# A change to a kernel

A Trainium2 kernel in raw Bass. Each change is traced through the code before it is run; then its result is given, and at the end why.

## The inputs

From the reference program:

~~~python
D_MODEL = 1024
BATCH = 1
SEQ = 512
DEPTH = 1
MIX_WIDTH = D_MODEL
ATT_WIDTH = MIX_WIDTH // 2
GMLP_WIDTH = MIX_WIDTH - ATT_WIDTH
ATT_HEAD_DIM = 64
N_ATT_HEADS = ATT_WIDTH // ATT_HEAD_DIM
N_GMLP_GROUPS = 8
GMLP_GROUP_DIM = GMLP_WIDTH // N_GMLP_GROUPS
CHUNK = 128
Q_BLOCK = 128
D_FF = 2816
CONV_WIDTH = 3
EPS = 1e-6
Q_END = ATT_WIDTH
K_END = 2 * ATT_WIDTH
V_END = 3 * ATT_WIDTH
U_END = V_END + GMLP_WIDTH
G_END = U_END + GMLP_WIDTH
IN_COLS = G_END + N_ATT_HEADS
CHUNK_2 = 64
LEFT_CHUNKS = 8
BAND = (LEFT_CHUNKS + 1) * CHUNK_2
MLA_HEADS = 8
MLA_Q_RANK = 256
MLA_KV_RANK = 128
MLA_NOPE = 64
MLA_ROPE = 32
MLA_QK = MLA_NOPE + MLA_ROPE
MLA_V = 64
ROPE_THETA = 10000.0
CA_HEADS = 8
CA_HEAD_DIM = 64
REL_CLIP = 128
D_MIX = MLA_HEADS * MLA_V + CA_HEADS * CA_HEAD_DIM
D_IN = MLA_Q_RANK + MLA_KV_RANK + MLA_ROPE + 3 * CA_HEADS * CA_HEAD_DIM
N_MOD = 6
NEG_INF = -1e30
_drawn_inputs = setup_inputs
def setup_inputs(seed=0):
    out = dict(first_inputs(seed))
    for name, value in second_inputs(seed + 1).items():
        if name != "x":
            out[name + "_2"] = value
    return out
def setup_inputs(seed=0):
    import zlib
    import numpy as np
    out = dict(_drawn_inputs(seed))
    spreads = {}
    factors = {'norm_mix_g': 3.442,
     'gmlp_norm_g': 8.0,
     'norm_ffn_g': 4.451,
     'conv_b': 8.0,
     'g_attn_norm_2': 6.946,
     'g_q_latent_2': 8.0,
     'g_kv_latent_2': 5.34,
     'g_mla_q_2': 8.0,
     'g_mla_k_2': 8.0,
     'g_ca_q_2': 8.0,
     'g_ca_k_2': 8.0,
     'conv_b_2': 17.98,
     'g_mlp_norm_2': 6.337}
    for name, (base, spread) in spreads.items():
        noise = np.random.default_rng([zlib.crc32(name.encode()), seed]).standard_normal(out[name].shape)
        drawn = base * np.exp(spread * noise) if base else spread * noise
        out[name] = __import__('jax').numpy.asarray(drawn.astype(out[name].dtype))
    for name, factor in factors.items():
        out[name] = (out[name] * factor).astype(out[name].dtype)
    return out
~~~

## The kernel

This version passes the check below. Parts that the changes do not touch are left out, as marked.

~~~python
from contextlib import ExitStack
import numpy as np
import concourse.bass as bass
from concourse import mybir
ALU = mybir.AluOpType
ACT = mybir.ActivationFunctionType
F32 = mybir.dt.float32
F32R = mybir.dt.float32r
BF16 = mybir.dt.bfloat16
I32 = mybir.dt.int32
AX_X = mybir.AxisListType.X
P = 128
D = 1024
T = 512
KD = D // P
TB = T // P
HEADS = 8
HD = 64
PAIRS = HEADS // 2
# ... lines 20 to 36 left out
H = T // 2
ROW_PAD = 248
SMALL_PAD = 128
STREAM1 = [("ua", 1), ("vg", 2), ("ub", 1), ("f", 1), ("v", 2), ("qk", PAIRS), ("out", KD // 2), ("up", KF)]
STREAM2 = [("kvr", 1), ("ql", 1), ("cqk", PAIRS), ("cv", 2), ("mq", 1), ("mkv", 1), ("out", KD // 2), ("up", KF)]
# ... lines 42 to 67 left out
def build(nc, xT, cols_in, stream1, down1, stream2, down2, ada, c_row, w_spatial_T, b_spatial_rows, positions, rel_rows, outT):
    ctx = ExitStack()
    with ctx:
        def sem(name):
            return ctx.enter_context(nc.semaphore(name))
        def sb(name, shape, dt=F32, scope=ctx):
            return scope.enter_context(nc.sbuf_tensor(name, shape, dt))
# ... lines 75 to 98 left out
        scratch = [sb(f"scratch{s}", [P, T]) for s in range(4)]
        ss_acc = sb("ss_acc", [P, T])
        ss_final = sb("ss_final", [P, T])
        trig_room = ada_raw[:, :, :].rearrange("p k c -> p (k c)")
        q_trig, k_trig, ang, turn = [trig_room[:, T * b:T * b + T] for b in range(4)]
        pos_i = turn.bitcast(I32)
        def col(name, j=0):
            return cols[:, bass.ds(COLS[name][0] + j, 1)]
        def col_at(name, a, b):
            c = COLS[name][0]
            return cols[a:b, c:c + 1]
        with ExitStack() as s:
            acth = sb("acth", [P, KF, T], F32R, s)
            actl = sb("actl", [P, KF, T], F32R, s)
        with ExitStack() as s:
            v1 = sb("v1", [P, TB, 512], F32, s)
            u_sb = sb("u_sb", [P, 4, T], F32, s)
            q1 = sb("q1", [P, PAIRS, T], F32, s)
            k1 = sb("k1", [P, PAIRS, T], F32, s)
            dec_q = sb("dec_q", [P, T], F32R, s)
# ... lines 119 to 125 stand in the diff
            wsT = sb("wsT", [P, HEADS, P], F32, s)
            bsp = sb("bsp", [P, 4, P], F32, s)
            vsum = sb("vsum", [P, TB * HEADS], F32, s)
            vrs = sb("vrs", [P, TB * HEADS], F32, s)
            neg_max1 = sb("neg_max1", [P, 32], F32, s)
            row_sum1 = sb("row_sum1", [P, 32], F32, s)
            ident1 = sb("ident1", [P, P], F32, s)
            ident_b1 = sb("ident_b1", [P, P], BF16, s)
            causal_b = sb("causal_b", [P, P], BF16, s)
            sb("to_row1", [P, SMALL_PAD], F32, s)
            with ExitStack() as s2:
                vg = sb("vg", [P, TB, 512], F32, s2)
            with ExitStack() as s2:
                ol = sb("ol", [P, PAIRS, T], F32R, s2)
        with ExitStack() as s:
            qlh = sb("qlh", [P, 2, T], F32R, s)
            qll = sb("qll", [P, 2, T], F32R, s)
            kvh = sb("kvh", [P, T], F32R, s)
# ... lines 144 to 150 stand in the diff
            ident2 = sb("ident2", [P, P], F32, s)
            ident_b2 = sb("ident_b2", [P, P], BF16, s)
            flip = sb("flip", [P, P], F32, s)
            flip_r = sb("flip_r", [P, P], F32R, s)
            ones96 = sb("ones96", [P, P], F32, s)
            ones64 = sb("ones64", [P, P], F32, s)
            chunk_b = sb("chunk_b", [P, P], BF16, s)
            sb("to_row2", [P, SMALL_PAD], F32, s)
            sq2 = [sb(f"sq2{b}", [P, T], F32, s) for b in range(2)]
            sqk = [sb(f"sqk{b}", [P, T], F32, s) for b in range(2)]
            with ExitStack() as s2:
                cq = sb("cq", [P, PAIRS, T], F32, s2)
                ck = sb("ck", [P, PAIRS, T], F32, s2)
                rel = [sb(f"rel{b}", [P, T], F32, s2) for b in range(2)]
                rel_h = [sb(f"rel_h{b}", [P, T], F32R, s2) for b in range(4)]
                rel_l = [sb(f"rel_l{b}", [P, T], F32R, s2) for b in range(4)]
            with ExitStack() as s2:
                mq = sb("mq", [P, HEADS, T], F32, s2)
                mk = sb("mk", [P, HEADS, T], F32, s2)
        landed = [sem(f"landed{s}") for s in range(2)]
# ... lines 171 to 213 left out
        mixing.mm, mixing.bias, mixing.done = sems("mixing", "mm", "bias", "done")
        att = Stage()
        att.qk, att.max, att.exp, att.rinv, att.norm, att.pt, att.ptc, att.pv = sems("att", "qk", "max", "exp", "rinv", "norm", "pt", "ptc", "pv")
# ... lines 217 to 227 left out
        lat = Stage()
        lat.hi, lat.lo = sems("lat", "hi", "lo")
        P1 = {"u": [1, 2, 8, 9], "vg0": 3, "vg": [4, 5, 6, 7], "f": 10, "v0": 11, "v": [12, 13, 14, 15],
              "q": [16, 18, 20, 22], "k": [17, 19, 21, 23]}
        P2 = {"kv": 1, "rope": 2, "ql": [3, 4], "q": [5, 7, 9, 11], "k": [6, 8, 10, 12], "v0": 13, "v": [14, 15, 16, 17],
              "mq": [18 + 2 * x for x in range(HEADS)], "mk": [19 + 2 * x for x in range(HEADS)], "mv": [34, 35, 36, 37]}
        V2_BANKS = bank[4:6] + bank[0:2]
        MV_BANKS = bank[4:6] + bank[2:4]
        JOB_KV, JOB_QL = 0, 1
        def job_c(p, which):
            return 2 + 2 * p + which
        def job_m(hd, which):
            return 2 + 2 * PAIRS + 2 * hd + which
        N_SQ = {}
        for x in range(2 + 2 * PAIRS + 2 * HEADS):
            N_SQ[x] = x + 1 + (x >= JOB_QL)
        def c_bank(p):
            return (6, 4, 0)[p % 3]
        def m_bank(hd):
# ... lines 247 to 254 stand in the diff
        MIX_BANKS = [bank[4], bank[7], bank[5], bank[6]]
        FIRST_OUT = bank[2:4]
        OUT_BANKS = bank[3:7]
        PIECES = [(KD - 2, 0, OUT_BANKS[2]), (KD - 1, 0, OUT_BANKS[3]), (KD - 2, 1, OUT_BANKS[0]), (KD - 1, 1, OUT_BANKS[1])]
        WHOLE = KD - 2
        DOWN_PIECES = [bank[5], bank[7]]
        def unit(a, step):
            return a * STEPS + step
        def width(step):
            return P * (step % TB + 1)
        def scores_banks(a, V):
            if a == 0:
                return [bank[(2 * V + e) % 3] for e in range(2)]
            return [bank[b] for b in ((2, 3), (0, 1))[V % 2]]
        def head_tiles(a, p):
            if a == 0:
                return oh[:, p, :], ol[:, p, :]
            k = (None, 4, 0)[a] + p
            return xh[:, k, :], xl[:, k, :]
# ... lines 274 to 329 left out
        def _(pool):
# ... lines 331 to 366 left out
            def constant(ins):
                nonlocal made
                made += 1
                ins.then_inc(setup2, 1)
# ... lines 371 to 389 left out
            def rel_parts(hd):
                source, high, low = rel[hd % 2], rel_h[hd % 4], rel_l[hd % 4]
                pool.wait_ge(rel_landed[hd % 2], 32 * (hd // 2 + 1))
                if hd >= 4:
                    pool.wait_ge(att.qk, 2 * unit(1, TB * (hd // 2 - 1)))
# ... lines 395 to 406 left out
        def _(act):
# ... lines 408 to 419 left out
            def split_quarter(n, x, used, value):
# ... lines 421 to 424 left out
                ins = act.activation(wh[m % 2][:, w * x:w * x + w], raw[m % 2][:, w * x:w * x + w], ACT.Copy)
                if x == 3:
                    ins.then_inc(hi_done, 1)
# ... lines 428 to 433 left out
            def rsqrt(out, mean_of, width, eps, done, count, times=1):
                act.activation(out, mean_of, ACT.Ln, bias=eps[:, :], scale=float(times * times) / width).then_inc(done, 1)
                act.wait_ge(done, count + 1)
                act.activation(out, out, ACT.Exp, scale=-0.5).then_inc(done, 1)
# ... lines 438 to 440 left out
            def norm_high(norm, eps, shift=None, aside=()):
                for x in range(2 * KD):
# ... lines 443 to 445 left out
                    if x == KD - 1:
                        norm_rsqrt(norm, 1, eps)
                    act.wait_ge(norm.tmp, x + 1)
                    if shift is None:
                        act.activation(xh[:, k, half(j)], norm_tile(x), ACT.Copy).then_inc(norm.hi, 1)
                    else:
                        act.activation(xh[:, k, half(j)], norm_tile(x), ACT.Identity, bias=mod[:, shift, k:k + 1]).then_inc(norm.hi, 1)
            def heads_high(a, p):
                act.wait_ge(att.pv, unit(a, TB * (p + 1)))
                act.activation(head_tiles(a, p)[0], HEADS_BANKS[p % 2][:, :], ACT.Copy).then_inc(heads.hi, 1)
            def attend(a, prob, probT, neg_max, row_sum, col0, beside=None):
                for step in range(STEPS + LAG):
                    if beside is not None:
                        beside(step)
                    if TURN_LAG <= step < STEPS + TURN_LAG:
                        V, w = unit(a, step - TURN_LAG), width(step - TURN_LAG)
                        act.wait_ge(att.pt, V + 1)
                        if V >= 2:
                            act.wait_ge(att.pv, V - 1)
# ... lines 465 to 476 stand in the diff
                heads_high(a, PAIRS - 1)
            def piece(res, norm, x):
                m, j, _ = PIECES[x]
                square(norm, m, res.h, WHOLE + x + 1, WHOLE + x + 1, half(j))
            def residual_out(res, norm, base):
                for c in range(KD // 2):
                    if c < KD // 2 - 1:
                        for m in (2 * c, 2 * c + 1):
                            square(norm, m, res.h, m + 1, m + 1)
                        split_next(base + c, res.mm, 2 * c + 2)
                piece(res, norm, 0)
                piece(res, norm, 1)
                norm_rsqrt(norm, 0, eps_c)
                piece(res, norm, 2)
            def after_out(res, norm, base):
                return {3: lambda: piece(res, norm, 3)} | quarters(base + KD // 2 - 1, res.mm, WHOLE + len(PIECES))
            def residual_down(res, norm, base, aside=None):
                def tile(m, base, i=None):
                    for e in range(2):
# ... lines 496 to 506 left out
            def up(L, base):
                act.preload_act_table(ACT.Silu)
                with act.Fori(0, KF // 2) as i:
                    def start(r):
                        act.wait_ge(L.mm, i * 4 + (r + 1))
                        act.activation(scratch[r][:, :], bank[r][:, :], ACT.Identity, bias=col(L.b, i * 4 + r),
# ... lines 513 to 543 left out
            act.activation(csil[:, :], c_raw, ACT.Exp, scale=-1.0).then_inc(csil_done, 1)
            act.wait_ge(csil_done, 1)
            act.activation(csil[:, :], csil[:, :], ACT.Ln, bias=ones[:, 0:1]).then_inc(csil_done, 1)
            act.wait_ge(csil_done, 2)
            act.activation(csil[:, :], csil[:, :], ACT.Exp, scale=-1.0).then_inc(csil_done, 1)
# ... lines 549 to 566 left out
            act.activation(lf[0][:, :], bank[4][:, :], ACT.Abs, bias=col("b_forget")).then_inc(forget.act, 1)
            act.wait_ge(forget.act, 1)
            act.activation(lf[0][:, :], lf[0][:, :], ACT.Exp, scale=-1.0).then_inc(forget.act, 1)
            act.wait_ge(forget.act, 2)
            act.activation(lf[0][:, :], lf[0][:, :], ACT.Ln, bias=ones[:, 0:1]).then_inc(forget.act, 1)
# ... lines 572 to 580 left out
            def beside(step):
                p, x = step // TB + 1, step % TB
                if p < PAIRS and x == 1:
                    queries(p)
                if p < PAIRS and x == 3:
                    split_next(7 + p, p1.mm, P1["k"][p])
                t = step - (STEPS - TB - 1)
                if 0 <= t < 4:
                    act.wait_ge(p1.mm, P1["k"][PAIRS - 1])
                    act.wait_ge(mixing.done, t + 1)
                    act.activation(xh[:, 4 + t, :], scratch[t][:, :], ACT.Copy).then_inc(mix.hi, 1)
            attend(0, prob1, probT1, neg_max1, row_sum1, 0, beside)
# ... lines 593 to 595 left out
            def sines():
# ... lines 597 to 599 left out
                act.activation(q_trig[64:96, :], turn[64:96, :], ACT.Sin, bias=halfpi_c[64:96, :], scale=-1.0).then_inc(trig.act, 1)
                act.activation(k_trig[0:64, :], turn[0:64, :], ACT.Sin, bias=halfpi_c[0:64, :], scale=-1.0).then_inc(trig.act, 1)
# ... lines 602 to 627 left out
            def head_root(job, width, ss_bank, times=1):
# ... lines 629 to 632 left out
                act.activation(r[:, :], ss_bank[:, :], ACT.Ln, bias=(eps_c if times == 1 else eps64_c)[:, :],
                               scale=float(times * times) / width).then_inc(head.root, 1)
                act.wait_ge(head.root, job + 1)
                act.activation(r[:, :], r[:, :], ACT.Exp, scale=-0.5).then_inc(head.rstd, 1)
# ... lines 637 to 652 left out
            for p in range(PAIRS + 1):
                if p < PAIRS:
# ... lines 655 to 674 left out
            attend(1, prob2, probT2, neg_max2, row_sum2, 0, next_chunk)
# ... lines 676 to 691 left out
            attend(2, prob2, probT2, neg_max2, row_sum2, 2 * STEPS, next_chunks)
# ... lines 693 to 697 left out
        def _(dve):
            def ada_sum(a):
                dve.wait_ge(ada_landed, a * 16 + 16)
                if isinstance(a, int) and a < ADA_EARLY:
                    dve.tensor_tensor(ada_raw[:, :, :], ada_raw[:, :, :],
                                      csil[:, :].rearrange("p (e k) -> p e k", e=1).broadcast_to([P, ADA_TILES, D]),
                                      ALU.mult).then_inc(ada_scaled, 1)
                    dve.wait_ge(ada_scaled, a + 1)
                else:
                    dve.wait_ge(csil_moved, 2)
                    for e, c in enumerate(CSIL_HALVES):
                        part = ada_raw[:, :, T * e:T * e + T]
                        dve.tensor_tensor(part, part, c[:, :].rearrange("p (e k) -> p e k", e=1).broadcast_to([P, ADA_TILES, T]),
                                          ALU.mult).then_inc(ada_scaled, 1)
# ... lines 712 to 719 left out
            def norm_tiles(norm, scale, shift=None, aside=None):
                for x in range(2 * KD + 1):
                    if x == 3 and aside is not None:
                        aside()
                    if x < 2 * KD:
# ... lines 725 to 729 left out
                        dve.scalar_tensor_tensor(norm_tile(x), h[:, k, half(j)], scale(k), scratch[1][:, half(j)], ALU.mult, ALU.mult).then_inc(norm.tmp, 1)
# ... lines 731 to 738 left out
            def add_residual(res, m, b, value, gain, tokens=slice(0, T)):
# ... lines 740 to 742 left out
                else:
                    dve.scalar_tensor_tensor(h[:, m, tokens], b[:, tokens], mod[:, gain, bass.ds(m, 1)], h[:, m, tokens], ALU.mult, ALU.add).then_inc(res.h, 1)
# ... lines 745 to 764 left out
            def add_weighted(n, m, norm, tokens=slice(0, T)):
                dve.wait_ge(weighted_acc, n + 1)
                dve.wait_ge(norm.sq, n + 1)
                dve.scalar_tensor_tensor(ss_acc[:, tokens], scratch[0][:, tokens], final_w[:, bass.ds(m, 1)], ss_acc[:, tokens],
                                         ALU.mult, ALU.add).then_inc(weighted_acc, 1)
# ... lines 770 to 787 left out
            def up(L, ada_too):
                def four_tiles(i, ada_chunks):
                    def conv(r):
                        for tap in (1, 0):
# ... lines 792 to 796 left out
                            dve.scalar_tensor_tensor(scratch[r][:, d:T], bank[r][:, 0:T - d], col(L.w, i * 12 + (3 * r + tap)),
                                                     scratch[r][:, d:T], ALU.mult, ALU.add).then_inc(L.tap if tap else L.conv, 1)
                    def gated(r):
                        dve.wait_ge(L.conv, i * 4 + (r + 1))
                        dve.wait_ge(L.silu, i * 2 + (r - 1))
                        dve.tensor_tensor(scratch[r][:, :], scratch[r][:, :], scratch[r - 2][:, :], ALU.mult).then_inc(L.gated, 1)
                    def low(r):
                        dve.wait_ge(L.hi, i * 2 + (r - 1))
                        dve.tensor_tensor(actl[:, i * 2 + (r - 2), :], scratch[r][:, :], acth[:, i * 2 + (r - 2), :].bitcast(F32), ALU.subtract).then_inc(L.lo, 1)
                    if ada_chunks > 0:
                        ada_sum(i * 2 + 3)
                    conv(0)
                    conv(1)
                    if ada_chunks > 1:
                        ada_sum(i * 2 + 4)
                    conv(2)
                    gated(2)
                    conv(3)
                    gated(3)
                    low(2)
                    low(3)
                with dve.Fori(0, KF // 2 - 1) as i:
                    four_tiles(i, 2 if ada_too else 0)
                four_tiles(KF // 2 - 1, 1 if ada_too else 0)
            def heads_low(a, p):
                high, low = head_tiles(a, p)
                dve.wait_ge(heads.hi, PAIRS * a + p + 1)
                dve.tensor_tensor(low, HEADS_BANKS[p % 2][:, :], high.bitcast(F32), ALU.subtract).then_inc(heads.lo, 1)
            def attend(a, prob, neg_max, row_sum, col0, before=None, beside=None):
                for step in range(STEPS + NORM_LAG):
                    if step < STEPS:
                        if before is not None:
                            before(step)
                        V, w, c = unit(a, step), width(step), col0 + 2 * step
                        if a == 0:
                            for e in range(2):
                                dve.wait_ge(att.qk, 2 * V + e + 1)
                                dve.tensor_reduce(neg_max[:, c + e:c + e + 1], scores_banks(a, V)[e][:, 0:w], AX_X, ALU.max, negate=True).then_inc(att.max, 1)
                        else:
                            b = (2, 0)[V % 2]
                            dve.wait_ge(att.qk, 2 * V + 2)
                            dve.tensor_reduce(neg_max[:, c:c + 2], psum[:, b:b + 2, 0:w], AX_X, ALU.max, negate=True).then_inc(att.max, 2)
                        if beside is not None:
                            beside(step)
                    if step >= NORM_LAG:
                        v = step - NORM_LAG
                        V, w, c = unit(a, v), width(v), col0 + 2 * v
# ... lines 844 to 851 stand in the diff
            def mix_low(e0, count, tile0, source):
                for e in range(count):
                    dve.wait_ge(mix.hi, e0 + e + 1)
                    dve.tensor_tensor(xl[:, tile0 + e, :], source(e)[:, :], xh[:, tile0 + e, :].bitcast(F32), ALU.subtract).then_inc(mix.lo, 1)
            zero(norm_mix, ss_acc)
            def input_sums(j):
                for n in range(KD * j, KD * j + KD):
                    dve.wait_ge(norm_mix.acc, n + 1)
                    dve.wait_ge(norm_mix.sq, n + 1)
                    dve.tensor_tensor(ss_acc[:, half(j)], ss_acc[:, half(j)], sq_room(n), ALU.add).then_inc(norm_mix.acc, 1)
            input_sums(0)
            dve.wait_ge(cols_landed, 16)
            norm_tiles(norm_mix, lambda k: col("mix_g", k), None, lambda: input_sums(1))
            dve.wait_ge(csil_done, 3)
            dve.tensor_tensor(csil[:, :], csil[:, :], c_raw, ALU.mult).then_inc(csil_done, 1)
            dve.wait_ge(csil_done, 4)
            ada_sum(0)
            for t in range(TB):
                dve.wait_ge(p1.act, 3 + t)
                dve.tensor_tensor(scratch[2 + t % 2][:, :], vg[:, t, :], vg[:, t, :], ALU.mult).then_inc(gate.sq, 1)
# ... lines 872 to 881 left out
            dve.tensor_tensor_scan(dec_all[:, :], scratch[0][:, :], lf[1][:, :], 0.0, ALU.mult, ALU.add).then_inc(forget.dve, 1)
# ... lines 883 to 885 left out
            dve.tensor_scalar(dec_all[0:32, :], dec_q[0:32, :].bitcast(F32), -1.0, None, ALU.mult).then_inc(decay.dve, 1)
            dve.tensor_scalar(dec_all[32:64, :], lf[0][32:64, :], -1.0, None, ALU.mult).then_inc(decay.dve, 1)
# ... lines 888 to 890 left out
            dve.tensor_scalar(dec_q[0:64, :], dec_all[0:64, :], 0.0, 1.0, ALU.mult, ALU.add).then_inc(decay.dve, 1)
            dve.wait_ge(decay.dve, 6)
            dve.wait_ge(gate.rstd, 2)
            for t in range(TB):
                groups = vg[:, t, :].rearrange("p (g d) -> p g d", g=HEADS)
                dve.tensor_tensor(groups, groups,
                                  vrs[:, HEADS * t:HEADS * t + HEADS].rearrange("p (g c) -> p g c", c=1).broadcast_to([P, HEADS, HD]),
                                  ALU.mult).then_inc(gate.done, 1)
# ... lines 899 to 902 left out
            for t in range(4):
                dve.wait_ge(mixing.mm, t + 1)
                dve.scalar_tensor_tensor(scratch[t][:, :].rearrange("p (n i) -> p n i", n=TB), MIX_BANKS[t][:, :].rearrange("p (n i) -> p n i", n=TB),
                                         col("gmlp_g", t), bsp[:, t:t + 1, :].broadcast_to([P, TB, P]), ALU.mult, ALU.add).then_inc(mixing.bias, 1)
                dve.wait_ge(mixing.bias, t + 1)
                dve.tensor_tensor(scratch[t][:, :], scratch[t][:, :], u_sb[:, t, :], ALU.mult).then_inc(mixing.done, 1)
# ... lines 909 to 912 left out
            def decay_head(hd):
                if hd < HEADS:
                    dve.tensor_scalar(dec_k[hd % 4][:, :], dec_all[:, :], col("head_row", hd), None, ALU.mult).then_inc(decay.head, 1)
            decay_head(0)
            decay_head(1)
            def next_keys(step):
                p = step // TB + 1
                if p < PAIRS and step % TB == 3:
                    keys(p)
            def beside(step):
                if step % TB < 2:
                    decay_head(2 * (step // TB) + 2 + step % TB)
                t = step - (STEPS - TB)
                if 0 <= t < 4:
                    mix_low(t, 1, 4 + t, lambda e: scratch[t])
            attend(0, prob1, neg_max1, row_sum1, 0, next_keys, beside)
# ... lines 929 to 936 left out
            for j, g in enumerate(("attn2_g", "mlp2_g")):
                a = COLS[g][0]
                dve.scalar_tensor_tensor(modA[:, j, :], mod[:, 3 * j + 1, :], 1.0, cols[:, a:a + KD], ALU.add, ALU.mult).then_inc(mod_done, 1)
            a = COLS["final_g"][0]
            gains = cols[:, a:a + KD]
            dve.tensor_tensor(final_w[:, :], gains, gains, ALU.mult).then_inc(mod_done, 1)
            dve.wait_ge(mod_done, 4)
            dve.tensor_scalar(final_w[:, :], final_w[:, :], EPS, None, ALU.add).then_inc(mod_done, 1)
            dve.tensor_tensor(modA[:, 0, :], modA[:, 0, :], gains, ALU.mult).then_inc(mod_done, 1)
# ... lines 946 to 950 left out
            steps = [
                lambda: dve.tensor_copy(ang, pos_i),
                lambda: dve.tensor_scalar(ang, ang, col("inv_freq"), None, ALU.mult),
                lambda: dve.tensor_scalar(turn, ang, float(0.5 / np.pi), TURNS, ALU.mult, ALU.add),
                lambda: dve.tensor_scalar(turn, turn, -TURNS, None, ALU.add),
                lambda: dve.scalar_tensor_tensor(ang, turn, -C1, ang, ALU.mult, ALU.add),
                lambda: dve.scalar_tensor_tensor(ang, turn, -C2, ang, ALU.mult, ALU.add),
                lambda: dve.scalar_tensor_tensor(ang, turn, -C3, ang, ALU.mult, ALU.add),
# ... lines 959 to 964 left out
            def trig_rows():
                dve.wait_ge(trig.act, 5)
                dve.wait_ge(trig.dve, 9)
                dve.tensor_scalar(q_trig, q_trig, col("mq_g"), col("q_sign"), ALU.mult, ALU.mult).then_inc(trig.row, 1)
                dve.tensor_scalar(k_trig, k_trig, col("mkr_g"), col("k_sign"), ALU.mult, ALU.mult).then_inc(trig.row, 1)
# ... lines 970 to 973 left out
            dve.tensor_tensor(k_rope[64:P, :], bank[1][64:P, :], k_trig[64:P, :], ALU.mult).then_inc(rope.dve, 1)
            dve.tensor_tensor(turn[64:P, :], bank[1][0:64, :], k_trig[0:64, :], ALU.mult).then_inc(rope.dve, 1)
# ... lines 976 to 981 left out
            dve.scalar_tensor_tensor(r[:, :], bank[0][:, :], col("kvl_g"), r[:, :], ALU.mult, ALU.mult).then_inc(head.pre, 1)
            r = head_rstd(JOB_QL)
            for t in range(2):
                dve.scalar_tensor_tensor(scratch[2 + t][:, :], bank[2 + t][:, :], col("ql_g", t), r[:, :], ALU.mult, ALU.mult).then_inc(head.pre, 1)
# ... lines 986 to 991 left out
            for k in range(KD):
                dve.scalar_tensor_tensor(h[:, k, :], h[:, k, :], col("final_g", k), ss_acc[:, :], ALU.mult, ALU.mult).then_inc(norm_final.tmp, 1)
            for p in range(PAIRS):
                for which, (out, g) in enumerate(((cq, "cq_g"), (ck, "ck_g"))):
                    r = head_rstd(job_c(p, which))
                    dve.scalar_tensor_tensor(out[:, p, :], bank[c_bank(p) + which][:, :], col(g), r[:, :], ALU.mult, ALU.mult).then_inc(head.done, 1)
# ... lines 998 to 1000 left out
            attend(1, prob2, neg_max2, row_sum2, 0)
# ... lines 1002 to 1004 left out
            for hd in range(HEADS):
# ... lines 1006 to 1010 left out
                dve.tensor_tensor(mq[:, hd, :], tile[:, :], q_trig, ALU.mult).then_inc(head.pre, 1)
                dve.wait_ge(head.pre, 4 + 2 * hd)
                dve.tensor_tensor(mq[:, hd, :], mq[:, hd, :], r[:, :], ALU.mult).then_inc(head.done, 1)
                tile = bank[m_bank(hd) + 1]
                r = head_rstd(job_m(hd, 1))
                dve.scalar_tensor_tensor(mk[0:64, hd, :], tile[0:64, :], col_at("mk_g", 0, 64), r[0:64, :], ALU.mult, ALU.mult).then_inc(head.pre, 1)
                dve.tensor_tensor(mk[64:P, hd, :], k_rope[64:P, :], r[64:P, :], ALU.mult).then_inc(head.done, 1)
            attend(2, prob2, neg_max2, row_sum2, 2 * STEPS)
# ... lines 1019 to 1024 left out
        def _(pe):
            def split_product(out, lhs, rhs, first, last):
                for n, (a, b) in enumerate(((0, 0), (0, 1), (1, 0))):
                    ins = pe.matmul(out, lhs[a], rhs[b], start=first and n == 0, stop=last and n == 2)
                return ins
# ... lines 1030 to 1033 left out
            def features_tile(out, slot, e, tokens=slice(0, T), inputs=inputs):
                for k in range(KD):
                    a = PAIR_COLS * k + P * e
                    ins = split_product(out[:, tokens], weights(slot, a, a + P), inputs(k, tokens.start, tokens.stop), k == 0, k == KD - 1)
                return ins
            def normed_pair(banks, slot, mm, norm, aside):
                for j in range(2):
                    for k in range(KD):
# ... lines 1042 to 1044 left out
                        for e in range(2):
                            a = PAIR_COLS * k + P * e
                            ins = split_product(banks[e][:, half(j)], weights(slot, a, a + P), inputs(k, H * j, H * j + H), k == 0, k == KD - 1)
                            if j == 1 and k == KD - 1:
                                ins.then_inc(mm, 1)
            def tokens_tiles(banks, order, slots, n0, mm, ready=None):
                for c in range(2):
                    pe.wait_ge(lo_done, n0 + c + 1)
                    for t in order:
                        if c == 0 and ready is not None:
                            ready(t)
                        for kk in range(4):
                            k = 4 * c + kk
                            ins = split_product(banks[t][:, :], inputs(k, P * t, P * t + P), weights(slots[c], 512 * kk, 512 * kk + 512),
                                                k == 0, k == KD - 1)
                        if c == 1 or t == order[-1]:
                            ins.then_inc(mm, 1)
            def norm_sum(norm, j, acc, count):
                pe.wait_ge(acc, count)
                pe.matmul(SS_BANKS[j][:, half(j)], ones[:, :], ss_acc[:, half(j)], start=True, stop=True).then_inc(norm.ss, 1)
            def attend(a, ready, scores, bias, v, prob, probT, ident, beside=None):
                for step in range(STEPS + LAG):
                    if step < STEPS:
# ... lines 1068 to 1078 stand in the diff
                    if beside is not None:
                        beside(step)
                    if TURN_LAG <= step < STEPS + TURN_LAG:
                        V, i = unit(a, step - TURN_LAG), (step - TURN_LAG) % TB
                        pe.wait_ge(att.norm, 2 * V + 2)
                        if V >= 1:
# ... lines 1085 to 1091 stand in the diff
                        pe.wait_ge(att.ptc, V + 1)
                        if p >= 2 and i == 0:
                            pe.wait_ge(heads.lo, PAIRS * a + p - 1)
                        for j in range(i + 1):
                            for e in range(2):
                                r, c = HD * e, HD * (2 * p + e)
                                ins = pe.matmul(HEADS_BANKS[p % 2][r:r + HD, P * i:P * i + P], v[:, j, c:c + HD],
                                                probT[V % 2][:, e, P * j:P * j + P], start=j == 0, stop=j == i)
                        ins.then_inc(att.pv, 1)
            def mixed(a, k, t0=0, t1=T):
                if k >= PAIRS:
                    return inputs(k, t0, t1)
                high, low = head_tiles(a, k)
                return high[:, t0:t1], low[:, t0:t1]
            def first_out(base, a, k):
                for e in range(2):
                    c = PAIR_COLS * k + P * e
                    ins = split_product(FIRST_OUT[e][:, :], weights(base % 2, c, c + P), mixed(a, k), k == PAIRS, k == PAIRS - 1)
                return ins
            def out_begins(base, a, step):
                if step < STEPS:
                    return
                if step == STEPS:
                    pe.wait_ge(lo_done, base + 1)
                    if a == 0:
                        pe.wait_ge(mix.lo, 4)
# ... lines 1118 to 1125 stand in the diff
                    ins = first_out(base, a, k)
                    if k == PAIRS - 1:
                        ins.then_inc(res.mm, 2)
                def inputs(k, t0, t1):
                    return mixed(a, k, t0, t1)
                for m in range(2, WHOLE):
                    n = base + m // 2
                    if m % 2 == 0:
                        pe.wait_ge(lo_done, n + 1)
                    if m >= 4:
                        pe.wait_ge(res.h, m - 2)
                    features_tile(OUT_BANKS[m % 4], n % 2, m % 2, inputs=inputs).then_inc(res.mm, 1)
                n = base + WHOLE // 2
                pe.wait_ge(lo_done, n + 1)
                for x, (m, j, b) in enumerate(PIECES):
                    pe.wait_ge(res.h, WHOLE - 3 + x)
                    if x == 3:
                        norm_sum(norm, 0, norm.acc, WHOLE + 3)
                    features_tile(b, n % 2, m % 2, half(j), inputs).then_inc(res.mm, 1)
            def residual_down(L, res, base, norm):
                def two_tiles(i, first=False):
                    m0, c0 = (0, base) if first else (2, base + 4)
                    for r in range(2):
                        for e in range(2):
# ... lines 1150 to 1153 left out
                            for kk in range(KF // 2):
# ... lines 1155 to 1157 left out
                                ins = split_product(bank[4 + r][:, :], weights(slot, P * kk, P * kk + P), (acth[:, k, :], actl[:, k, :]),
                                                    k == 0, k == KF - 1)
                            ins.then_inc(res.mm, 1)
# ... lines 1161 to 1168 left out
                for m, j, e in ((KD - 2, None, 0), (KD - 2, None, 1), (KD - 1, 1, 0), (KD - 1, 0, 0), (KD - 1, 0, 1), (KD - 1, 1, 1)):
# ... lines 1170 to 1176 left out
                    for kk in range(KF // 2):
# ... lines 1178 to 1180 left out
                        ins = split_product(out[:, tokens], weights(n % 2, P * kk, P * kk + P), (acth[:, k, tokens], actl[:, k, tokens]),
                                            k == 0, k == KF - 1)
                    if (j, e) != (1, 0):
                        ins.then_inc(res.mm, 1)
# ... lines 1185 to 1227 left out
            for t in range(4):
                for c in range(TB):
                    for g in (2 * t, 2 * t + 1):
                        a = HD * (g % 2)
                        ins = pe.matmul(MIX_BANKS[t][a:a + HD, P * c:P * c + P], vg[:, c, HD * g:HD * g + HD], wsT[:, g, :], start=True, stop=True)
                ins.then_inc(mixing.mm, 1)
# ... lines 1234 to 1238 left out
            def next_pair(quarter):
                p, e, k0 = quarter // 4 + 1, quarter % 4 // 2, 4 * (quarter % 2)
                if p >= PAIRS:
# ... lines 1242 to 1246 left out
                elif k0 == 0:
                    pe.wait_ge(p1.act, 9 + p)
                for k in range(k0, k0 + 4):
                    a = PAIR_COLS * k + P * e
                    ins = split_product(NEXT_BANK[:, :], weights(n % 2, a, a + P), inputs(k), k == 0, k == KD - 1)
                    if k == KD - 1:
                        ins.then_inc(p1.mm, 1)
# ... lines 1254 to 1273 left out
            attend(0, forgetting_ready, forgetting, decays, v1, prob1, probT1, ident1, beside)
# ... lines 1275 to 1278 left out
            def head_sum(job, out, ones_of, squares):
                pe.wait_ge(head.sq, N_SQ[job])
                for n, sq in enumerate(squares):
                    ins = pe.matmul(out[:, :], ones_of[:, :], sq[:, :], start=n == 0, stop=n == len(squares) - 1)
                ins.then_inc(head.ss, 1)
# ... lines 1284 to 1300 left out
            for p in range(PAIRS):
                n = BASE2["cqk"] + p
                pe.wait_ge(lo_done, n + 1)
                for which in range(2):
                    if p == 0 and which == 0:
                        pe.wait_ge(norm_final.rstd, 1)
                    elif p == 1:
                        pe.wait_ge(head.root, which + 1)
                    elif p == 2:
                        pe.wait_ge(lat.lo, 3)
                        pe.wait_ge(rope.dve, 2)
                    elif p == 3:
# ... lines 1313 to 1319 left out
            def pairs_taken(t):
                if t == 2:
                    pair_sums(PAIRS - 1)
# ... lines 1323 to 1325 left out
            def chunked_ready(step):
                if step == 0:
                    pe.wait_ge(head.root, job_c(PAIRS - 1, 1) + 1)
                if step == 1:
                    pe.wait_ge(head.done, 2 * PAIRS)
                    pe.wait_ge(p2.dve, TB)
            def chunked(p, i, e, out, w):
                pe.matmul(out[:, 0:w], cq[rows(e), p, P * i:P * i + P], ck[rows(e), p, 0:w], start=True, stop=False)
            def relative(p, i, e, out, w):
                hd = 2 * p + e
                if i == 0:
                    pe.wait_ge(rel_low, hd + 1)
                pe.matmul(out[:, 0:w], flip_r[:, :], rel_h[hd % 4][:, T - w:T], start=False, stop=False)
                return pe.matmul(out[:, 0:w], flip_r[:, :], rel_l[hd % 4][:, T - w:T], start=False, stop=True)
            nq, nk = BASE2["mq"], BASE2["mkv"]
            def mla_head(hd):
                if hd == 0:
                    pe.wait_ge(lo_done, nk + 1)
                    pe.wait_ge(att.exp, 2 * unit(1, STEPS - 1))
                if hd == 1:
                    pe.wait_ge(att.exp, 2 * unit(1, STEPS))
                if hd >= 3:
                    pe.wait_ge(head.done, 2 * PAIRS + 2 * (hd - 2))
                for k in range(2):
                    a = 1024 * k + P * hd
                    ins = split_product(bank[m_bank(hd)][:, :], weights(nq % 2, a, a + P), (qlh[:, k, :], qll[:, k, :]), k == 0, k == 1)
# ... lines 1352 to 1359 stand in the diff
                split_product(MV_BANKS[t][:, :], (kvh[:, P * t:P * t + P], kvl[:, P * t:P * t + P]), weights(nk % 2, 1024, 1536),
                              True, True).then_inc(p2.mm, 1)
            for hd in range(1, HEADS + 1):
                if 2 <= hd < HEADS:
                    mla_head(hd)
                if hd == HEADS:
                    mla_values(0)
                    mla_values(1)
                for which in range(2):
                    x = job_m(hd - 1, which)
                    if hd == 1:
                        pe.wait_ge(heads.lo, 2 * PAIRS)
                    if hd >= 2:
                        pe.wait_ge(head.root, x - 1)
                    head_sum(x, bank[6 + which], ones96, [(sq2, sqk)[which][(hd - 1) % 2]])
            mla_values(2)
            mla_values(3)
            def latent_ready(step):
                if step == 0:
                    pe.wait_ge(p2.dve, 2 * TB)
                if step == 1:
                    pe.wait_ge(head.done, 2 * PAIRS + 2 * HEADS)
# ... lines 1382 to 1387 left out
            attend(2, latent_ready, latent, chunk_mask, v2, prob2, probT2, ident2, lambda step: out_begins(BASE2["out"], 2, step))
# ... lines 1389 to 1406 left out
def kernel(**inputs):
    import concourse.bacc as bacc
# ... lines 1409 to 1415 left out
    qk = np.concatenate([np.concatenate([w[:, P * p:P * p + P], w[:, 512 + P * p:512 + P * p + P]], 1) for p in range(PAIRS)], 1)
# ... lines 1417 to 1423 left out
    cqk = np.concatenate([np.concatenate([ca[:, P * p:P * p + P], ca[:, 512 + P * p:512 + P * p + P]], 1) for p in range(PAIRS)], 1)
# ... lines 1425 to 1461 left out
    half = ROPE // 2
    inv = np.power(f32(ROPE_THETA), -np.arange(half, dtype=f32) / f32(half)).astype(f32)
    features("inv_freq", np.tile(inv, P // half))
    sign = np.concatenate([-np.ones(half, f32), np.ones(half, f32)])
    scale = f32(MLA_QK ** -0.5)
    features("q_sign", np.concatenate([np.ones(96, f32), sign]) * scale)
    features("k_sign", np.concatenate([np.ones(64, f32), sign, sign]))
    packed = np.concatenate([parts[name].astype(f32) for name in COLS], 1)
    distance = np.clip(T - 1 - np.arange(REL_LEN), -REL_CLIP, REL_CLIP)
    arrays = {
        "xT": f["x"][0].T,
        "cols_in": packed,
        "stream1": stream1,
        "down1": down_chunks(f["w_down"][0]),
        "stream2": stream2,
        "down2": down_chunks(f["w_down_2"][0]),
        "ada": f["w_ada_2"][0].T.reshape(N_ADA, ADA_TILES, P, D).transpose(0, 2, 1, 3).reshape(N_ADA * P, ADA_TILES * D),
        "c_row": f["c_2"].reshape(1, D),
        "w_spatial_T": f["w_spatial"][0].transpose(2, 0, 1).reshape(P, HEADS * P),
        "b_spatial_rows": np.repeat(f["b_spatial"][0].reshape(4, 2, 1, P), HD, axis=2).transpose(1, 2, 0, 3).reshape(P, 4 * P),
# ... lines 1482 to 1488 stand in the diff
        args[name] = nc.dram_tensor(name, a.shape, mybir.dt.from_np(a.dtype), kind="ExternalInput").ap()
    outT = nc.dram_tensor("outT", (D, T), F32, kind="ExternalOutput").ap()
    build(nc, **args, outT=outT)
    r = run_bass_kernel_spmd(nc, [arrays], core_ids=[0])
    return np.ascontiguousarray(r.results[0]["outT"].T).reshape(1, T, D)
~~~

## The check

Each version is built for the chip and then run in the instruction-level simulator with its race detector on. The run must end, and the outputs must be finite and agree with the reference within bounds. A version can fail by a data race, a semaphore race, a deadlock, NaN or inf, wrong values, a read of memory that it has not written, or a refusal by the build. The simulator fills memory that was never written with NaN and refuses most reads of bytes that still belong to an earlier tile.

## Change 1, to the kernel above

~~~diff
--- before.py
+++ after.py
@@ -119,7 +119,7 @@
             dec_all = sb("dec_all", [P, T], F32, s)
             dec_k = [sb(f"dec_k{b}", [P, T], F32R, s) for b in range(4)]
             lf = [sb(f"lf{b}", [P, T], F32, s) for b in range(2)]
-            prob1 = [sb(f"prob1{b}", [P, 2, T], F32, s) for b in range(3)]
+            prob1 = [sb(f"prob1{b}", [P, 2, T], F32, s) for b in range(4)]
             probT1 = [sb(f"probT1{b}", [P, 2, T], F32, s) for b in range(2)]
             oh = sb("oh", [P, PAIRS, T], F32R, s)
             csil = sb("csil", [P, D], F32, s)
@@ -144,7 +144,7 @@
             kvl = sb("kvl", [P, T], F32R, s)
             k_rope = sb("k_rope", [P, T], F32, s)
             v2 = sb("v2", [P, TB, 512], F32, s)
-            prob2 = [sb(f"prob2{b}", [P, 2, T], F32, s) for b in range(3)]
+            prob2 = [sb(f"prob2{b}", [P, 2, T], F32, s) for b in range(4)]
             probT2 = [sb(f"probT2{b}", [P, 2, T], F32, s) for b in range(2)]
             neg_max2 = sb("neg_max2", [P, 64], F32, s)
             row_sum2 = sb("row_sum2", [P, 64], F32, s)
@@ -247,8 +247,8 @@
             return (2, 0, 4)[hd % 3]
         STEPS = PAIRS * TB
         NORM_LAG = 1
-        TURN_LAG = 2
-        LAG = 3
+        TURN_LAG = 3
+        LAG = 4
         NEXT_BANK = bank[3]
         TURN_BANKS = psum[:, 4:6, :]
         HEADS_BANKS = bank[6:8]
@@ -465,12 +465,12 @@
                         act.activation(probT[V % 2][:, :, 0:w], TURN_BANKS[:, :, 0:w], ACT.Copy).then_inc(att.ptc, 1)
                     if step < STEPS:
                         V, w = unit(a, step), width(step)
-                        if V >= 3:
-                            act.wait_ge(att.pt, V - 2)
+                        if V >= 4:
+                            act.wait_ge(att.pt, V - 3)
                         for e in range(2):
                             c = col0 + 2 * step + e
                             act.wait_ge(att.max, 2 * V + e + 1)
-                            act.activation(prob[V % 3][:, e, 0:w], scores_banks(a, V)[e][:, 0:w], ACT.Exp, bias=neg_max[:, c:c + 1],
+                            act.activation(prob[V % 4][:, e, 0:w], scores_banks(a, V)[e][:, 0:w], ACT.Exp, bias=neg_max[:, c:c + 1],
                                            scale=1.0, accum_out=row_sum[:, c:c + 1]).then_inc(att.exp, 1)
                     if step > TB + LAG - 1 and (step - LAG) % TB == 0:
                         heads_high(a, (step - LAG) // TB - 1)
@@ -844,8 +844,8 @@
                         dve.wait_ge(att.exp, 2 * V + 2)
                         dve.reciprocal(row_sum[:, c:c + 2], row_sum[:, c:c + 2]).then_inc(att.rinv, 1)
                         dve.wait_ge(att.rinv, V + 1)
-                        dve.tensor_scalar(prob[V % 3][:, 0, 0:w], prob[V % 3][:, 0, 0:w], row_sum[:, c:c + 1], None, ALU.mult).then_inc(att.norm, 1)
-                        dve.tensor_scalar(prob[V % 3][:, 1, 0:w], prob[V % 3][:, 1, 0:w], row_sum[:, c + 1:c + 2], None, ALU.mult).then_inc(att.norm, 1)
+                        dve.tensor_scalar(prob[V % 4][:, 0, 0:w], prob[V % 4][:, 0, 0:w], row_sum[:, c:c + 1], None, ALU.mult).then_inc(att.norm, 1)
+                        dve.tensor_scalar(prob[V % 4][:, 1, 0:w], prob[V % 4][:, 1, 0:w], row_sum[:, c + 1:c + 2], None, ALU.mult).then_inc(att.norm, 1)
                     if step > TB + LAG and (step - LAG - 1) % TB == 0:
                         heads_low(a, (step - LAG - 1) // TB - 1)
                 heads_low(a, PAIRS - 1)
@@ -1068,11 +1068,11 @@
                         V, p, i, w = unit(a, step), step // TB, step % TB, width(step)
                         outs = scores_banks(a, V)
                         ready(step)
+                        if a == 0 and step:
+                            pe.wait_ge(att.exp, 2 * V - 1)
+                        elif step >= 2:
+                            pe.wait_ge(att.exp, 2 * V - 2)
                         for e in range(2):
-                            if a == 0 and 2 * V + e >= 3:
-                                pe.wait_ge(att.exp, 2 * V + e - 2)
-                            elif a > 0 and step >= 2:
-                                pe.wait_ge(att.exp, 2 * V - 2)
                             scores(p, i, e, outs[e], w)
                         for e in range(2):
                             bias(p, i, e, outs[e], w).then_inc(att.qk, 1)
@@ -1085,7 +1085,7 @@
                             pe.wait_ge(att.ptc, V)
                         for e in range(2):
                             for j in range(i + 1):
-                                ins = pe.transpose(TURN_BANKS[:, e, P * j:P * j + P], prob[V % 3][:, e, P * j:P * j + P], ident[:, :])
+                                ins = pe.transpose(TURN_BANKS[:, e, P * j:P * j + P], prob[V % 4][:, e, P * j:P * j + P], ident[:, :])
                         ins.then_inc(att.pt, 1)
                     if step >= LAG:
                         V, p, i = unit(a, step - LAG), (step - LAG) // TB, (step - LAG) % TB
@@ -1118,8 +1118,7 @@
                     else:
                         pe.wait_ge(heads.lo, PAIRS * a)
                     pe.wait_ge(att.exp, 2 * unit(a, STEPS - 1))
-                for k in ((4, 5), (6,), (7,))[step - STEPS]:
-                    first_out(base, a, k)
+                first_out(base, a, PAIRS + step - STEPS)
             def residual_out(res, norm, base, a):
                 for k in range(PAIRS):
                     pe.wait_ge(heads.lo, PAIRS * a + k + 1)
@@ -1352,8 +1351,8 @@
                 ins.then_inc(p2.mm, 1)
                 split_product(bank[m_bank(hd) + 1][:, :], weights(nk % 2, P * hd, P * hd + P), (kvh[:, :], kvl[:, :]), True, True).then_inc(p2.mm, 1)
             def first_heads(step):
-                if step in (STEPS, STEPS + 1):
-                    mla_head(step - STEPS)
+                if step in (STEPS + 1, STEPS + 2):
+                    mla_head(step - STEPS - 1)
             attend(1, chunked_ready, chunked, relative, v2, prob2, probT2, ident2, first_heads)
             def mla_values(t):
                 pe.wait_ge(head.done, 2 * PAIRS + 2 * (6 + t // 2))
@@ -1482,7 +1481,7 @@
         "positions": f["positions_2"].reshape(1, T).astype(np.int32),
         "rel_rows": f["rel_bias_2"][0][:, distance + REL_CLIP],
     }
-    nc = bacc.Bacc("TRN2", target_bir_lowering=False, num_devices=1, dynamic_dma_scratch_size=4096)
+    nc = bacc.Bacc("TRN2", target_bir_lowering=False, num_devices=1, dynamic_dma_scratch_size=2048)
     args = {}
     for name, a in arrays.items():
         a = arrays[name] = np.ascontiguousarray(a)
~~~

### Trace

1. Hunks in order.
- prob1 and prob2 each grow from 3 to 4 slots of [P, 2, T] F32, 4 KiB per partition each.
- TURN_LAG goes 2→3 and LAG 3→4. ACT's and PE's `attend` bodies use both, DVE's only LAG.
- ACT's wait on att.pt becomes `V >= 4`, `V - 3`, and the slot becomes `V % 4`.
- DVE's normalisation uses slot `V % 4`; its heads_low lines stay as context.
- PE's att.exp wait moves in front of both score matmuls.
- The PE transpose reads `prob[V % 4]`.
- out_begins issues one k per step.
- first_heads moves to steps 17 and 18.
- The DMA scratch size goes from 4096 to 2048.

2. Prob slots. Can exp overwrite a slot before its transpose? Unit V=4 writes slot 0, last used by unit 0. ACT waits att.pt ≥ 1, which the last transpose of unit 0 increments. Middle: V=9 waits 6, meaning units 0..5 are turned, and slot 1 was unit 5's. Last: V=47 waits 44, and slot 3 was unit 43's. At V=16 the buffer changes to prob2, and slot 0 is fresh there. `act.wait_ge(att.pt, V - 3)` closes the question. All three engines use `% 4`, so names and slots agree.

3. Score banks, a=0. Unit V uses banks 2V%3 and (2V+1)%3. V=1 uses banks 2 and 0, and bank 0 held exp number 1; the new wait is 2V-1 = 1. V=5 uses banks 1 and 2; their earlier holders are exps 8 and 9, and the wait is 9. V=15 uses banks 0 and 1, holders 28 and 29, wait 29. The hoisted count is the stronger of the old pair. It waits on exp e=0 of the preceding unit, whose scores were already issued, so there is no cycle. For a>0, V and V-2 share banks and the wait is 2V-2, as before.

4. Turn and value pipeline. At step s, PE transposes unit s-3 after att.norm 2V+2. DVE normalises unit s-3 at its step s-2, which needs only exps of ACT step s-3. The transpose also waits att.ptc V, given by ACT at step s-1. ACT copies probT for unit s-3 after att.pt V+1 and att.pv V-1; that pv belongs to unit s-5, which PE finishes at step s-1. PE's value product for s-4 waits att.ptc V+1. With two probT slots this holds through the drain, steps 16 to 19. No cycle arises here.

5. out_begins. PE's loop is now range(20), so steps 16, 17, 18, 19 give k = 4, 5, 6, 7. All four k appear once, and `start` falls at k == PAIRS == 4. For bank 2 at a=0, unit 14 holds banks 1 and 2; the wait att.exp 2*15 = 30 covers it. For a=2, unit 46 holds banks 2 and 3 and is covered likewise. mix.lo 4 comes from DVE step 15, before anything that needs PE step 16. This hunk is sound as far as printed.

6. first_heads. mla_head(0) at step 17 waits exps through unit 30 of the global count (2*31 = 62) before banks 2 and 3. mla_head(1) at step 18 waits 64 before banks 0 and 1. Both steps lie below 20, and the later loop starts mla_head at 2. Nothing is lost.

7. Heads copies on ACT under LAG=4. The condition `step > TB + LAG - 1` is step > 7, and (step-4)%4 == 0. Steps 8, 12, 16 give p = 0, 1, 2, all inside range(20), and the closing call gives p = 3. heads.hi rises by 4 per attend.

8. Does DVE's heads_low still visit all four pairs? Its loop is `for step in range(STEPS + NORM_LAG)`, steps 0..16, because NORM_LAG stays 1. The condition is `step > TB + LAG` with `(step - LAG - 1) % TB == 0`, so step > 8 and (step-5)%4 == 0. Step 9 gives p = 4//4-1 = 0. Step 13 gives p = 1. The next match is step 17, beyond the last trip. The call after the loop is `heads_low(a, PAIRS - 1)`, p = 3. With LAG=3 the matches were steps 8, 12 and 16, for p = 0, 1, 2. So heads_low(a, 2) is never issued, in any of the three attends.

9. Consequence for the count. Each heads_low does `.then_inc(heads.lo, 1)`, so for a=0 heads.lo ends at 3. Inside attend, PE's waits `PAIRS * a + p - 1` are 1 for p=2 and 2 for p=3, met at DVE steps 9 and 13. residual_out then loops k = 0..3 on `pe.wait_ge(heads.lo, PAIRS * a + k + 1)`, needing 1, 2, 3, 4. The last needs 4. The next printed heads_low calls are in attend(1), whose scores come from the same PE queue behind this wait, so DVE cannot reach them. PE stops for good.

10. What happens just before the stop? At k=2 the wait for 3 is met by p=3's increment, and first_out reads head_tiles(0, 2): `ol[:, 2, :]`, never written under that name. ol is opened in a scope after vg closed, both 8 KiB per partition, so those bytes probably hold vg's old t=2 block: finite data, already written. A simulator that polices the earlier owner could refuse this read before the hang; finite stale bytes would otherwise only feed a bank whose result is never reached.

11. Space. The two prob buffers belong to separate top scopes, so each scope grows by 4 KiB while the scratch setting falls by 2048. The total cannot be formed, since many buffers are left out. The Trainium skill's SBUF page gives 224 KiB per partition less descriptor scratch, which does not settle it.

12. Weighing. The slot rotation, bank waits and output order hold. The omitted heads_low for pair 2 is certain on every schedule: heads.lo stops at 3 and PE's wait for 4 is never met. The stale read of ol's pair 2 precedes it, but likely meets finite bytes written earlier as vg. The forecast is a hang in the first residual_out, with a refused stale read as the second possibility and a lack of space as a remote third.

Verdict before the run: it deadlocks (chance of passing: 3 in 100).

### Result

The version read memory that it had not written, or went out of bounds.

~~~text
RuntimeError: Attempt to read data for sbuf tensor ol (id: 66) accessed memory that's potentially conflicting with
  - vg (line 74, 
~~~

## Trying a fix

Steps 8 and 10 found this: DVE skips `heads_low(a, 2)`, so `first_out` reads unwritten `ol[:, 2, :]`. Id 66 is `ol`'s; line 74, where the message is cut, is `vg`'s, the return in `sb`. The repair must issue pair 2 after the loop, before pair 3.

~~~diff
--- before.py
+++ after.py
@@ -849,4 +849,5 @@
                     if step > TB + LAG and (step - LAG - 1) % TB == 0:
                         heads_low(a, (step - LAG - 1) // TB - 1)
+                heads_low(a, PAIRS - 2)
                 heads_low(a, PAIRS - 1)
             def mix_low(e0, count, tile0, source):
~~~

DVE now splits pairs 0 and 1 at steps 9 and 13 and pairs 2 and 3 after the loop, so `heads.lo` rises by 4 in each attend. ACT gives `heads.hi` for pair 2 at its step 16 from units PE has finished at step 15, without waiting for DVE's tail. No space is added. The remaining risk is a later fault the first one hid, likely in left-out callbacks of the second and third attends. Chance of passing: 84 in 100.

The patched version passed the check.

The run confirms the skipped call as the fault, though not on a chip. The patch cures it: pair 2 again follows unit 15's normalisation, as before the change. "The repair must issue pair 2 after the loop" is false: testing `step > TB + LAG - 1` and `(step - LAG) % TB == 0`, with the argument `(step - LAG) // TB - 1`, would issue it at step 16, inside the loop. No run tested that or any hunk alone.

## Why change 1 failed

The rule that decides is the check's own: it "refuses most reads of bytes that still belong to an earlier tile", and a tile opened in a later scope owns its bytes only once written. Before the change, a LAG of 3 put pair 2 at step 16, the last trip of `range(STEPS + NORM_LAG)`.

On a chip (not run) the same code would multiply by a stale low part, then PE would wait for a fourth increment that cannot come: harm.

The trace in hindsight. Steps 8 and 9 found the omitted call and the count of 3. The error is the weighing in step 12, on a doubt that step 10 left open. Step 10 said "finite stale bytes would otherwise only feed a bank whose result is never reached", and step 12 ranked the hang first although it admitted that the stale read "precedes it". The doubt, that a simulator "could refuse this read", is answered by the printed check; `ol` takes the place of `vg` in a later scope, as step 10 itself noticed. Order on PE's queue, k=2 before k=3, then puts the refusal ahead of the wait for 4. The hang is the same fault's later effect, and the patched version does not have it: with the call restored, heads.lo reaches 4.

The bank counts of step 3 recount correctly.

To carry over. When a pipeline lag grows, recount the trips of every engine's loop whose body tests that lag, including loops bounded by another constant. If a skipped producer also leaves a counting semaphore short, check whether a later producer's increment releases a read of the unwritten tile before the hang.
